# Spreading the output-projection weight preparation around the last attention head's transposes, and re-spacing that head's remaining work in the projection's hook

A Trainium2 kernel in Tile, reviewed for correctness before it was run.

## The reference

~~~python
import math
import jax, jax.numpy as jnp
from jax import lax
import numpy as np
D_MODEL = 1024
BATCH = 1
SEQ = 512
DEPTH = 2
N_EVEN = (DEPTH + 1) // 2
N_ODD = DEPTH // 2
ATTN_HEADS = 4
QK_DIM = 64
V_DIM = 2 * QK_DIM
ATTN_WIDTH = ATTN_HEADS * V_DIM
Q_BLOCK = 128
LRU_WIDTH = D_MODEL // 2
LRU_HEADS = 4
LRU_HEAD_DIM = LRU_WIDTH // LRU_HEADS
CONV_WIDTH = 4
LRU_C = 8.0
LRU_MIN_RAD = 0.9
LRU_MAX_RAD = 0.999
Q_COLS = ATTN_HEADS * 2 * QK_DIM
K_COLS = ATTN_HEADS * 2 * QK_DIM
V_COLS = ATTN_WIDTH
IN_COLS = Q_COLS + K_COLS + V_COLS + 2 * LRU_WIDTH
MIX_WIDTH = ATTN_WIDTH + LRU_WIDTH
FOURIER_GROUPS = 4
FOURIER_GROUP_DIM = D_MODEL // FOURIER_GROUPS
D_FF = -(-8 * D_MODEL // (3 * 256)) * 256
EPS = 1e-6
kernel_name = 'hybrid_diffattn_rglru_fnet_encoder'
def rmsnorm(x, g):
    xf = x.astype(jnp.float32)
    y = xf * lax.rsqrt(jnp.mean(xf * xf, axis=-1, keepdims=True) + EPS) * g.astype(jnp.float32)
    return y.astype(x.dtype)
def alibi_slopes(n_heads):
    return jnp.exp2(-8.0 * jnp.arange(1, n_heads + 1, dtype=jnp.float32) / n_heads)
def diff_attention(q, k, v, lam, lam_init, subln_g):
    B, S = q.shape[0], q.shape[1]
    nb = S // Q_BLOCK
    scale = QK_DIM ** -0.5
    slopes = alibi_slopes(ATTN_HEADS)[None, :, None, None, None]
    kpos = jnp.arange(S)
    qb = q.reshape(B, nb, Q_BLOCK, ATTN_HEADS, 2, QK_DIM).transpose(1, 0, 2, 3, 4, 5)
    def block(args):
        qi, bi = args
        s = jnp.einsum('bqhmd,bkhmd->bhmqk', qi, k,
                       preferred_element_type=jnp.float32) * scale
        qpos = bi * Q_BLOCK + jnp.arange(Q_BLOCK)
        dist = jnp.abs(qpos[:, None] - kpos[None, :]).astype(jnp.float32)
        p = jax.nn.softmax(s - slopes * dist, axis=-1)
        a = p[:, :, 0] - lam * p[:, :, 1]
        return jnp.einsum('bhqk,bkhd->bqhd', a.astype(v.dtype), v)
    o = lax.map(block, (qb, jnp.arange(nb)))
    o = o.transpose(1, 0, 2, 3, 4).reshape(B, S, ATTN_HEADS, V_DIM)
    o = rmsnorm(o, subln_g) * (1.0 - lam_init)
    return o.reshape(B, S, ATTN_WIDTH)
def centred_depthwise_conv(x, w, b):
    C = x.shape[-1]
    pad_l = CONV_WIDTH // 2
    pad_r = CONV_WIDTH - 1 - pad_l
    y = lax.conv_general_dilated(x, w[:, None, :], window_strides=(1,),
                                 padding=[(pad_l, pad_r)],
                                 dimension_numbers=('NWC', 'WIO', 'NWC'),
                                 feature_group_count=C)
    return y + b
def _lin_combine(left, right):
    a1, b1 = left
    a2, b2 = right
    return a1 * a2, a2 * b1 + b2
def rg_lru(x, w_a, b_a, w_i, b_i, lam, reverse):
    B, S, C = x.shape
    xh = x.reshape(B, S, LRU_HEADS, LRU_HEAD_DIM)
    r = jax.nn.sigmoid(jnp.einsum('bshi,hij->bshj', xh, w_a).reshape(B, S, C) + b_a)
    i = jax.nn.sigmoid(jnp.einsum('bshi,hij->bshj', xh, w_i).reshape(B, S, C) + b_i)
    log_a = LRU_C * r.astype(jnp.float32) * jax.nn.log_sigmoid(lam.astype(jnp.float32))
    a = jnp.exp(log_a)
    u = jnp.sqrt(-jnp.expm1(2.0 * log_a)) * (i * x).astype(jnp.float32)
    _, h = lax.associative_scan(_lin_combine, (a, u), axis=1, reverse=reverse)
    return h.astype(x.dtype)
def hybrid_mixer(h, w_in, w_out, lq1, lk1, lq2, lk2, subln_g, conv_w, conv_b,
                 wa, ba, wi, bi, lru_lam, lam_init):
    B, S, _ = h.shape
    z = h @ w_in
    c1 = Q_COLS
    c2 = c1 + K_COLS
    c3 = c2 + V_COLS
    c4 = c3 + LRU_WIDTH
    q, k, v, xr, yg = jnp.split(z, [c1, c2, c3, c4], axis=-1)
    q = q.reshape(B, S, ATTN_HEADS, 2, QK_DIM)
    k = k.reshape(B, S, ATTN_HEADS, 2, QK_DIM)
    v = v.reshape(B, S, ATTN_HEADS, V_DIM)
    lam = (jnp.exp(jnp.sum(lq1.astype(jnp.float32) * lk1.astype(jnp.float32)))
           - jnp.exp(jnp.sum(lq2.astype(jnp.float32) * lk2.astype(jnp.float32)))
           + lam_init)
    attn = diff_attention(q, k, v, lam, lam_init, subln_g)
    xc = centred_depthwise_conv(xr, conv_w, conv_b)
    h_fwd = rg_lru(xc, wa[0], ba[0], wi[0], bi[0], lru_lam[0], False)
    h_bwd = rg_lru(xc, wa[1], ba[1], wi[1], bi[1], lru_lam[1], True)
    rec = (h_fwd + h_bwd) * jax.nn.gelu(yg, approximate=True)
    return jnp.concatenate([attn, rec], axis=-1) @ w_out
def fourier_mixer(h, w):
    B, S, D = h.shape
    g = h.astype(jnp.float32).reshape(B, S, FOURIER_GROUPS, FOURIER_GROUP_DIM)
    f = jnp.fft.fft2(g, axes=(1, 3), norm='ortho').real
    return f.reshape(B, S, D).astype(h.dtype) @ w
def swiglu(h, wg, wu, wd):
    return (jax.nn.silu(h @ wg) * (h @ wu)) @ wd
def setup_inputs(seed: int = 0) -> dict:
    key = jax.random.key(seed)
    ks = jax.random.split(key, 24)
    f32 = jnp.float32
    D = D_MODEL
    nrm = lambda k, shape, s: jax.random.normal(k, shape, f32) * s
    gain = lambda k, shape: 1.0 + 0.05 * jax.random.normal(k, shape, f32)
    rad2 = jax.random.uniform(ks[20], (N_EVEN, 2, LRU_WIDTH), f32,
                              LRU_MIN_RAD ** 2, LRU_MAX_RAD ** 2)
    a0 = jnp.sqrt(rad2)
    return {
        'x': jax.random.normal(ks[0], (BATCH, SEQ, D), f32),
        'ln_mix_pre': gain(ks[1], (DEPTH, D)),
        'ln_mix_post': gain(ks[2], (DEPTH, D)),
        'ln_ffn_pre': gain(ks[3], (DEPTH, D)),
        'ln_ffn_post': gain(ks[4], (DEPTH, D)),
        'w_in': nrm(ks[5], (N_EVEN, D, IN_COLS), D ** -0.5),
        'w_mix_out': nrm(ks[6], (N_EVEN, MIX_WIDTH, D), MIX_WIDTH ** -0.5),
        'lambda_q1': nrm(ks[7], (N_EVEN, QK_DIM), 0.1),
        'lambda_k1': nrm(ks[8], (N_EVEN, QK_DIM), 0.1),
        'lambda_q2': nrm(ks[9], (N_EVEN, QK_DIM), 0.1),
        'lambda_k2': nrm(ks[10], (N_EVEN, QK_DIM), 0.1),
        'attn_subln': gain(ks[11], (N_EVEN, V_DIM)),
        'conv_w': nrm(ks[12], (N_EVEN, CONV_WIDTH, LRU_WIDTH), CONV_WIDTH ** -0.5),
        'conv_b': nrm(ks[13], (N_EVEN, LRU_WIDTH), 0.01),
        'lru_w_a': nrm(ks[14], (N_EVEN, 2, LRU_HEADS, LRU_HEAD_DIM, LRU_HEAD_DIM), LRU_HEAD_DIM ** -0.5),
        'lru_b_a': nrm(ks[15], (N_EVEN, 2, LRU_WIDTH), 0.01),
        'lru_w_i': nrm(ks[16], (N_EVEN, 2, LRU_HEADS, LRU_HEAD_DIM, LRU_HEAD_DIM), LRU_HEAD_DIM ** -0.5),
        'lru_b_i': nrm(ks[17], (N_EVEN, 2, LRU_WIDTH), 0.01),
        'lru_lambda': jnp.log(a0) - jnp.log1p(-a0),
        'w_fourier_out': nrm(ks[18], (N_ODD, D, D), D ** -0.5),
        'w_ffn_gate': nrm(ks[19], (DEPTH, D, D_FF), D ** -0.5),
        'w_ffn_up': nrm(ks[21], (DEPTH, D, D_FF), D ** -0.5),
        'w_ffn_down': nrm(ks[22], (DEPTH, D_FF, D), D_FF ** -0.5),
    }
def reference(x, ln_mix_pre, ln_mix_post, ln_ffn_pre, ln_ffn_post, w_in, w_mix_out,
              lambda_q1, lambda_k1, lambda_q2, lambda_k2, attn_subln, conv_w, conv_b,
              lru_w_a, lru_b_a, lru_w_i, lru_b_i, lru_lambda, w_fourier_out,
              w_ffn_gate, w_ffn_up, w_ffn_down):
    for l in range(DEPTH):
        hn = rmsnorm(x, ln_mix_pre[l])
        if l % 2 == 0:
            e = l // 2
            lam_init = 0.8 - 0.6 * math.exp(-0.3 * l)
            m = hybrid_mixer(hn, w_in[e], w_mix_out[e], lambda_q1[e], lambda_k1[e],
                             lambda_q2[e], lambda_k2[e], attn_subln[e], conv_w[e], conv_b[e],
                             lru_w_a[e], lru_b_a[e], lru_w_i[e], lru_b_i[e], lru_lambda[e],
                             lam_init)
        else:
            m = fourier_mixer(hn, w_fourier_out[l // 2])
        x = x + rmsnorm(m, ln_mix_post[l])
        hn = rmsnorm(x, ln_ffn_pre[l])
        x = x + rmsnorm(swiglu(hn, w_ffn_gate[l], w_ffn_up[l], w_ffn_down[l]), ln_ffn_post[l])
    return x
_drawn_inputs = setup_inputs
def setup_inputs(seed=0):
    import zlib
    import numpy as np
    out = dict(_drawn_inputs(seed))
    spreads = {}
    factors = {'lambda_q2': 5.371,
     'lambda_k2': 26.618,
     'lru_b_a': 51.938,
     'lru_b_i': 31.575,
     'lambda_q1': 64.0,
     'lambda_k1': 64.0}
    for name, (base, spread) in spreads.items():
        noise = np.random.default_rng([zlib.crc32(name.encode()), seed]).standard_normal(out[name].shape)
        drawn = base * np.exp(spread * noise) if base else spread * noise
        out[name] = __import__('jax').numpy.asarray(drawn.astype(out[name].dtype))
    for name, factor in factors.items():
        out[name] = (out[name] * factor).astype(out[name].dtype)
    return out
~~~

## The kernel before

This version passed the check below.

~~~python
import math
from contextlib import ExitStack
import numpy as np
import concourse.bass as bass
import concourse.tile as tile
from concourse import mybir
from concourse._compat import with_exitstack
from concourse.masks import make_identity
F32 = mybir.dt.float32
F32R = mybir.dt.float32r
AF = mybir.ActivationFunctionType
ALU = mybir.AluOpType
AX = mybir.AxisListType
P = 128
D = 1024
S = 512
NT = S // P
KD = D // P
DFF = 2816
NF = DFF // P
HEADS = 4
QK = 64
EPS = 1e-6
LAM_INIT = 0.2
LRU_C = 8.0
NTILE = 33
NRAW = 3
LO_POOL = ()
HI_DVE = (4,5,6)
@with_exitstack
def encoder_kernel(
    ctx: ExitStack,
    tc: tile.TileContext,
    x, ln_mix_pre, ln_mix_post, ln_ffn_pre, ln_ffn_post, w_in, w_mix_out,
    lambda_q1, lambda_k1, lambda_q2, lambda_k2, attn_subln, conv_w, conv_b,
    lru_w_a, lru_b_a, lru_w_i, lru_b_i, lru_lambda, w_fourier_out,
    w_ffn_gate, w_ffn_up, w_ffn_down, alibi, dft_pos, dft_ch,
    out,
):
    nc = tc.nc
    V, A, G, T = nc.vector, nc.scalar, nc.gpsimd, nc.tensor
    const = ctx.enter_context(tc.tile_pool(name="const", bufs=1))
    xpool = ctx.enter_context(tc.tile_pool(name="xpool", bufs=1))
    hpool = ctx.enter_context(tc.tile_pool(name="hpool", bufs=1))
    gpool = ctx.enter_context(tc.tile_pool(name="gpool", bufs=2))
    raws = ctx.enter_context(tc.tile_pool(name="raws", bufs=NRAW))
    tiles = ctx.enter_context(tc.tile_pool(name="tiles", bufs=NTILE))
    small = ctx.enter_context(tc.tile_pool(name="small", bufs=8))
    dram = ctx.enter_context(tc.tile_pool(name="dram", bufs=1, space=bass.MemoryType.DRAM))
    psum = ctx.enter_context(tc.tile_pool(name="psum", bufs=8, space=bass.MemoryType.PSUM))
    uid = [0]
    def nm(s):
        uid[0] += 1
        return f"{s}_{uid[0]}"
    def tile1k(name, dtype=F32):
        return tiles.tile([P, 1024], dtype, name=nm(name), tag="t")
    def pair(name, dtype=F32):
        t_ = tile1k(name, dtype)
        return t_[:, 0:S], t_[:, S:2 * S]
    def bank(name):
        return psum.tile([P, S], F32, name=nm(name), tag="ps")
    def sm(name, n=1):
        return small.tile([P, n], F32, name=nm(name), tag=f"sm{n}")
    def f(ap):
        return ap.bitcast(F32)
    def order_after(ins, others):
        for b in others:
            tc.add_manual_dep(
                ins.ins, b.ins.name,
                mybir.DependencyInfo(mybir.DependencyClass.NoSync, mybir.DependencyReason.DATA),
                reason="order",
            )
    sets = {"name": None, "prev": [], "cur": []}
    def act(out_, in_, func, name, **kw):
        ins = A.activation(out_, in_, func, **kw)
        if sets["name"] != name:
            sets.update(name=name, prev=sets["cur"], cur=[])
        order_after(ins, sets["prev"])
        sets["cur"].append(ins)
        return ins
    def split(hi, lo, src, hi_eng=A, lo_eng=V):
        c = A.copy(hi, src) if hi_eng is A else hi_eng.tensor_copy(hi, src)
        lo_eng.tensor_tensor(out=lo, in0=src, in1=f(hi), op=ALU.subtract)
        return c
    def mm3(ps, l, r, start, stop, **kw):
        T.matmul(ps, lhsT=l[0], rhs=r[0], start=start, stop=False, **kw)
        T.matmul(ps, lhsT=l[0], rhs=r[1], start=False, stop=False, **kw)
        T.matmul(ps, lhsT=l[1], rhs=r[0], start=False, stop=stop, **kw)
    def gbc(ap, l, name, eng=G, after=None):
        g = gpool.tile([P, D], F32, name=nm(name), tag="g")
        d = eng.dma_start(g, ap[l:l + 1, :].broadcast_to([P, D]))
        if after is not None:
            order_after(d, [after])
        return g
    xt = [xpool.tile([P, D], F32, name=f"x{t}", tag=f"x{t}") for t in range(NT)]
    def load_x(t, n=1):
        for i in range(n):
            sl = slice(i * D // n, (i + 1) * D // n)
            nc.sync.dma_start(xt[t][:, sl], x[t * P:(t + 1) * P, sl])
    load_x(0, 2)
    grow = tile1k("grow")[0:1, :]
    nc.scalar.dma_start(grow, ln_mix_pre[0:1, :])
    units = []
    def unit_cols(ap, c0):
        return ("c", ap[:, c0:c0 + 256].rearrange("(kt p) f -> p kt f", p=P))
    def unit_rows(ap, r0):
        return ("r", ap[r0:r0 + 256, :].rearrange("(kt p) f -> p kt f", p=P))
    for u in (4, 5, 6, 7, "lru", 0, 2, 1, 3, 8, 9):
        if u == "lru":
            units.append(("l", None))
        else:
            units.append(unit_cols(w_in, u * 256))
    for u in (0, 2, 3, 1):
        units.append(unit_rows(w_mix_out, u * 256))
    def ffn_units(l):
        for u in range(NF // 2):
            units.append(unit_cols(w_ffn_gate[l], u * 256))
            units.append(unit_cols(w_ffn_up[l], u * 256))
        for u in range(NF // 2):
            units.append(unit_rows(w_ffn_down[l], u * 256))
    ffn_units(0)
    wfold = dram.tile([D, D], F32, name="wfold")
    wlast = dram.tile([P, D], F32, name="wlast")
    for u in range(4):
        units.append(unit_rows(wfold, u * 256))
    ffn_units(1)
    prepped = {}
    emitted = [0]
    consumed = [0]
    def prep_half(after=()):
        i = emitted[0]
        if i >= len(units):
            return
        kind, ap = units[i]
        halves = prepped.setdefault(i, [])
        h = len(halves)
        raw = raws.tile([P, 1024], F32, name=nm("raw"), tag="raw")
        if kind == "c":
            nc.sync.dma_start(raw.rearrange("p (k c) -> p k c", c=256), ap[:, 4 * h:4 * h + 4, :])
        elif kind == "r":
            nc.sync.dma_start(raw, ap[:, h, :])
        else:
            nc.sync.dma_start(raw.rearrange("p (dh j) -> p dh j", j=P),
                              (lru_w_a, lru_w_i)[h].rearrange("d h i j -> i (d h) j"))
        hi, lo = tile1k("whi", F32R), tile1k("wlo", F32R)
        order_after(split(hi, lo, raw, hi_eng=V if i in HI_DVE else A, lo_eng=G if i in LO_POOL else V), after)
        halves.append((hi, lo))
        if h:
            emitted[0] += 1
    rowx = {}
    def row_index(name, base, first):
        ix = const.tile([P, 1], mybir.dt.int32, name="ix" + name)
        G.iota(ix, pattern=[[0, 1]], base=base, channel_multiplier=-1)
        G.memset(ix[0:1, :], first)
        rowx[name] = bass.IndirectOffsetOnAxis(ap=ix, axis=0)
    def gather(tile_, rows_, ix):
        G.indirect_dma_start(out=tile_, out_offset=None, in_=rows_, in_offset=ix)
    def fold_w(g):
        a, b, c = (tile1k("fold") for _ in range(3))
        nc.sync.dma_start(a, w_fourier_out[g * 256:g * 256 + P, :])
        gather(b, w_fourier_out, rowx["w%d" % g])
        G.memset(b[0:1, :], 0.0)
        V.tensor_tensor(out=c, in0=a, in1=b, op=ALU.add)
        V.tensor_tensor(out=a, in0=a, in1=b, op=ALU.subtract)
        for z, w in enumerate((c, a)):
            G.dma_start(wfold[g * 256 + z * P:g * 256 + (z + 1) * P, :], w)
    def fold_last():
        a, b = tile1k("fold"), tile1k("fold", F32R)
        G.memset(a, 0.0)
        for q in range(3):
            nc.sync.dma_start(a[32 * q:32 * q + 4, :], w_fourier_out.rearrange("(g j) d -> g j d", j=256)[:, P, :])
        A.copy(b, a)
        V.tensor_tensor(out=b[32:64, :], in0=a[32:64, :], in1=f(b[32:64, :]), op=ALU.subtract)
        G.dma_start(wlast, f(b))
    def prep_one(after=()):
        prep_half(after)
        prep_half(after)
    last_unit = [len(units)]
    def next_unit(ahead=3):
        i = consumed[0]
        consumed[0] += 1
        while emitted[0] <= i + ahead and emitted[0] < last_unit[0]:
            prep_one()
        return prepped.pop(i)
    def wcol(unit, kt, c0, n):
        hi, lo = unit[kt // 4]
        o = (kt % 4) * 256 + c0
        return hi[:, o:o + n], lo[:, o:o + n]
    ident = const.tile([P, P], F32, name="ident")
    make_identity(nc, ident)
    junk = const.tile([P, S], F32, name="junk")
    for g in range(4):
        row_index("w%d" % g, g * 256 + 256, g * 256)
    row_index("c", 256, 0)
    row_index("d", P, P)
    row_index("oc", S, 256)
    row_index("od", 384, 384)
    mhalf = const.tile([P, 4], F32, name="mhalf")
    V.memset(mhalf, -0.5)
    RD = 1.0 / math.sqrt(D)
    def inv_rms(ssa, ssb):
        m0, m, r = sm("m"), sm("m"), sm("r")
        V.tensor_scalar(out=m0, in0=ssa, scalar1=EPS, scalar2=None, op0=ALU.add)
        V.tensor_tensor(out=m, in0=ssb, in1=m0, op=ALU.add)
        G.tensor_tensor(out=r, in0=m, in1=mhalf[:, 0:1], op=ALU.pow)
        return r
    def pre_stats(t, junk, after=None):
        ss = [sm("ss"), sm("ss")]
        for h in range(2):
            a = A.activation(junk[h], xt[t][:, h * S:(h + 1) * S], AF.Square, scale=RD, accum_out=ss[h])
            if after is not None:
                order_after(a, [after])
        return inv_rms(ss[0], ss[1])
    hn = {}
    def new_hn():
        hn["hi"] = hpool.tile([P, KD, S], F32R, name=nm("hnhi"), tag="hnhi")
        hn["lo"] = hpool.tile([P, KD, S], F32R, name=nm("hnlo"), tag="hnlo")
    def hns(kt, c0=0, n=S):
        return hn["hi"][:, kt, c0:c0 + n], hn["lo"][:, kt, c0:c0 + n]
    xn = {}
    def pre_norm(t, g, after=None):
        xs_ = pair("xn")
        r = pre_stats(t, xs_, after)
        for h in range(2):
            sl = slice(h * S, (h + 1) * S)
            V.scalar_tensor_tensor(out=xs_[h], in0=xt[t][:, sl], scalar=r, in1=g[h] if isinstance(g, list) else g[:, sl], op0=ALU.mult, op1=ALU.mult)
        xn[t] = xs_
    def turn_x(t):
        for h, xh in enumerate(xn.pop(t)):
            pt = bank("pT")
            for k in range(4):
                T.transpose(pt[:, k * P:(k + 1) * P], xh[:, k * P:(k + 1) * P], ident)
            dst = slice(t * P, (t + 1) * P)
            pv = pt.rearrange("p (k c) -> p k c", c=P)
            split(hn["hi"][:, h * 4:h * 4 + 4, dst], hn["lo"][:, h * 4:h * 4 + 4, dst], pv)
    def post_norm_a(ps, g):
        ys = pair("y")
        ss = [sm("ss"), sm("ss")]
        r = None
        for h in range(2):
            sq[0] = A.activation(junk, ps[h], AF.Square, scale=RD, accum_out=ss[h])
            if h:
                r = inv_rms(*ss)
            V.tensor_tensor(out=ys[h], in0=ps[h], in1=g[:, h * S:(h + 1) * S], op=ALU.mult)
        return ys, r
    sq = [None]
    def post_norm_b(t, ys, r):
        for h in range(2):
            sl = slice(h * S, (h + 1) * S)
            V.scalar_tensor_tensor(out=xt[t][:, sl], in0=ys[h], scalar=r, in1=xt[t][:, sl], op0=ALU.mult, op1=ALU.add)
    def post_norm(t, ps, g):
        post_norm_b(t, *post_norm_a(ps, g))
    def proj_tok(ks, lhs, chunk, tail, finish, late=None, hook=None, spare=False):
        ps = [[bank("pj"), bank("pj")] for _ in range(NT)]
        nk = len(ks)
        ws = {}
        ls = {}
        def part(t, h, i):
            if i not in ls:
                ls[i] = lhs(ks[i])
            if i not in ws:
                if not spare:
                    ls[i + 1] = lhs(ks[i + 1])
                ws[i], ws[i + 1] = next_unit(3 if i + 2 < nk else 2)
            mm3(ps[t][h], [a[:, t * P:(t + 1) * P] for a in ls[i]],
                [b[:, h * S:(h + 1) * S] for b in ws[i]], i == 0, i == nk - 1)
        def chunks(ts):
            for i0 in range(0, nk - tail, chunk):
                for t in ts:
                    for i in range(i0, i0 + chunk):
                        for h in range(2):
                            part(t, h, i)
                        if hook:
                            hook()
        chunks(range(NT - spare))
        for t in range(NT):
            seq = [(h, i) for h in range(2) for i in range(nk - tail, nk)]
            if spare and t == 0:
                seq.sort(key=lambda hi: hi[1] == nk - 1)
            for n, (h, i) in enumerate(seq):
                part(t, h, i)
                if hook:
                    hook()
                if late and t >= 2 and n == tail - 1:
                    late(t - 2)
            finish(t, ps[t])
            if spare and t == 0:
                chunks([NT - 1])
        if late:
            deferred.extend((lambda: late(2), lambda: late(3)))
    deferred = []
    def col_tiles(unit_list, consume, halves, late=False):
        if halves:
            pss = [bank("pc") for _ in unit_list]
            for h in range(2):
                for (u, c), ps in zip(unit_list, pss):
                    for kt in range(KD):
                        mm3(ps[:, h * 256:(h + 1) * 256], wcol(u, kt, c, P), hns(kt, h * 256, 256), kt == 0, kt == KD - 1)
                    if deferred and (h == 1 or c == P) and not (late and h == 0):
                        deferred.pop(0)()
                while late and deferred:
                    deferred.pop(0)()
            for i, ps in enumerate(pss):
                consume(i, ps)
        else:
            for i, (u, c) in enumerate(unit_list):
                ps = bank("pc")
                for kt in range(KD):
                    mm3(ps, wcol(u, kt, c, P), hns(kt), kt == 0, kt == KD - 1)
                consume(i, ps)
    vs = []
    def v_part(t, j):
        if j == 0:
            vs.append(bank("pv"))
        ps = vs[t][:, j * 256:(j + 1) * 256]
        for kt in range(KD):
            mm3(ps, hns(kt, t * P, P), wcol(uv[j], kt, 0, 256), kt == 0, kt == KD - 1)
        if j:
            hl = pair("v", F32R)
            split(*hl, vs[t])
            vs[t] = hl
    zeros = tile1k("zeros", F32R)[:, 0:S]
    V.memset(f(zeros), 0.0)
    ones = const.tile([1, P], F32R, name="ones")
    V.memset(f(ones), 1.0)
    pz = bank("pz")
    for n in range(10):
        T.matmul(pz, lhsT=zeros[:, 0:P], rhs=zeros, start=True, stop=True)
    new_hn()
    grows = [tile1k("grow", F32R)[0:1, :] for n in range(2)]
    split(*grows, grow)
    g_pre0 = [bank("pg"), bank("pg")]
    for h in range(2):
        for n in range(2):
            T.matmul(g_pre0[h], lhsT=ones, rhs=grows[n][:, h * S:(h + 1) * S], start=n == 0, stop=n == 1)
    pre_norm(0, g_pre0)
    prep_half()
    load_x(1)
    turn_x(0)
    prep_half()
    load_x(2)
    pre_norm(1, g_pre0)
    load_x(3)
    uv = [next_unit(-1)]
    v_part(0, 0)
    turn_x(1)
    pre_norm(2, g_pre0)
    prep_half()
    v_part(1, 0)
    turn_x(2)
    pre_norm(3, g_pre0)
    prep_half()
    uv.append(next_unit(-1))
    v_part(2, 0)
    turn_x(3)
    v_part(0, 1)
    v_part(3, 0)
    prep_one()
    v_part(1, 1)
    vecs = {}
    row0 = 0
    vrows = const.tile([P, P], F32, name="vrows")
    V.memset(vrows, 0.0)
    for name, ap in (
        ("cw", conv_w[0].rearrange("k (c p) -> (k c) p", p=P)),
        ("cb", conv_b[0].rearrange("(c p) -> c p", p=P)),
        ("ba", lru_b_a[0].rearrange("d (c p) -> (d c) p", p=P)),
        ("bi", lru_b_i[0].rearrange("d (c p) -> (d c) p", p=P)),
        ("lamv", lru_lambda[0].rearrange("d (c p) -> (d c) p", p=P)),
        ("subg", attn_subln[0].rearrange("(c p) -> c p", p=P)),
    ):
        n = ap.shape[0]
        nc.sync.dma_start(vrows[row0:row0 + n, :], ap)
        vecs[name] = (row0, n)
        row0 += n
    lv = const.tile([P, 4, QK], F32, name="lv")
    for n, ap in enumerate((lambda_q1, lambda_k1, lambda_q2, lambda_k2)):
        nc.sync.dma_start(lv[:, n, :], ap[0:1, :].broadcast_to([P, QK]))
    uxr = [next_unit(1), next_unit(0)]
    xc, xcs = [None] * 4, [None] * 4
    vcols = const.tile([P, P], F32, name="vcols")
    cw, cb, ba, bi, lamv, subg = (vcols[:, r:r + n] for r, n in vecs.values())
    def turn_vecs():
        pvec = bank("pvec")
        T.transpose(pvec[:, 0:P], vrows, ident)
        V.tensor_copy(vcols, pvec[:, 0:P])
    xcp = [None] * 2
    def take_xr(c, ps):
        if c % 2 == 0:
            xcp[c // 2] = pair("xc")
        y = xcp[c // 2][c % 2]
        A.activation(y, ps, AF.Identity, bias=cb[:, c:c + 1], scale=cw[:, 8 + c:9 + c])
        for k, (o, i_) in ((0, (slice(2, S), slice(0, S - 2))), (1, (slice(1, S), slice(0, S - 1))), (3, (slice(0, S - 1), slice(1, S)))):
            V.scalar_tensor_tensor(out=y[:, o], in0=ps[:, i_], scalar=cw[:, k * 4 + c:k * 4 + c + 1], in1=y[:, o], op0=ALU.mult, op1=ALU.add)
        xc[c], xcs[c] = y, pair("xcs", F32R)
        split(*xcs[c], y)
    def make_xr(c):
        ps = bank("pxr")
        for kt in range(KD):
            mm3(ps, wcol(uxr[c // 2], kt, (c % 2) * P, P), hns(kt), kt == 0, kt == KD - 1)
        take_xr(c, ps)
    turn_vecs()
    make_xr(0)
    prep_one()
    make_xr(1)
    prep_one()
    lam2 = const.tile([P, 2], F32, name="lam2")
    lj = const.tile([P, QK], F32, name="lj")
    for m in range(2):
        V.tensor_tensor(out=lj, in0=lv[:, 2 * m, :], in1=lv[:, 2 * m + 1, :], op=ALU.mult)
        V.reduce_sum(out=lam2[:, m:m + 1], in_=lj, axis=AX.X)
    elam = const.tile([P, 2], F32, name="elam")
    act(elam, lam2, AF.Exp, "exp")
    nlam = const.tile([P, 1], F32, name="nlam")
    V.scalar_tensor_tensor(out=nlam, in0=elam[:, 0:1], scalar=LAM_INIT, in1=elam[:, 1:2], op0=ALU.add, op1=ALU.subtract)
    V.tensor_scalar(out=nlam, in0=nlam, scalar1=-1.0, scalar2=None, op0=ALU.mult)
    subg2 = const.tile([P, 1], F32, name="subg2")
    V.tensor_scalar(out=subg2, in0=subg, scalar1=1.0 - LAM_INIT, scalar2=None, op0=ALU.mult)
    n8 = [const.tile([P, 8], F32, name=f"n8_{i}") for i in range(6)]
    V.tensor_scalar(out=n8[0], in0=lamv, scalar1=-1.0, scalar2=None, op0=ALU.mult)
    V.tensor_tensor(out=n8[1], in0=lamv, in1=n8[0], op=ALU.max)
    act(n8[2], n8[1], AF.Exp, "exp", scale=-1.0)
    V.tensor_scalar(out=n8[3], in0=n8[2], scalar1=2.0, scalar2=None, op0=ALU.add)
    V.reciprocal(n8[3], n8[3])
    V.tensor_tensor(out=n8[3], in0=n8[2], in1=n8[3], op=ALU.mult)
    V.tensor_tensor(out=n8[4], in0=n8[3], in1=n8[3], op=ALU.mult)
    V.memset(n8[5], 2.0 / 19.0)
    for k in (17, 15, 13, 11, 9, 7, 5, 3, 1):
        V.tensor_tensor(out=n8[5], in0=n8[5], in1=n8[4], op=ALU.mult)
        V.tensor_scalar(out=n8[5], in0=n8[5], scalar1=2.0 / k, scalar2=None, op0=ALU.add)
    V.tensor_tensor(out=n8[5], in0=n8[5], in1=n8[3], op=ALU.mult)
    V.tensor_scalar(out=n8[0], in0=n8[0], scalar1=0.0, scalar2=None, op0=ALU.max)
    V.tensor_tensor(out=n8[5], in0=n8[5], in1=n8[0], op=ALU.add)
    cl = const.tile([P, 8], F32, name="cl")
    clh = const.tile([P, 8], F32, name="clh")
    V.tensor_scalar(out=cl, in0=n8[5], scalar1=-LRU_C, scalar2=None, op0=ALU.mult)
    V.tensor_scalar(out=clh, in0=cl, scalar1=0.5, scalar2=None, op0=ALU.mult)
    ulru = next_unit(0)
    gates = {}
    last_ix = [None]
    def make_gates(c):
        for d in range(2):
            g2 = pair("gate")
            for n, b_ in enumerate((ba, bi)):
                ps = bank("pg")
                o = (d * 4 + c) * P
                mm3(ps, [w[:, o:o + P] for w in ulru[n]], xcs[c], True, True)
                act(g2[n], ps, AF.Sigmoid, "sigmoid", bias=b_[:, d * 4 + c:d * 4 + c + 1])
            last_ix[0] = G.tensor_tensor(out=g2[1], in0=g2[1], in1=xc[c], op=ALU.mult)
            gates[d, c] = g2
    lru_ac = {}
    thp = {}
    def lru_decay(d, c):
        r, ix = gates[d, c]
        if d == 0:
            thp[c] = pair("th")
        j = d * 4 + c
        th = thp[c][d]
        act(th, r, AF.Tanh, "exp", scale=clh[:, j:j + 1])
        act(r, r, AF.Exp, "exp", scale=cl[:, j:j + 1])
        V.scalar_tensor_tensor(out=th, in0=r, scalar=1.0, in1=th, op0=ALU.add, op1=ALU.mult)
        V.tensor_scalar(out=r, in0=th, scalar1=1.0, scalar2=None, op0=ALU.add)
        V.scalar_tensor_tensor(out=th, in0=th, scalar=2.0, in1=th, op0=ALU.add, op1=ALU.mult)
        lru_ac[d, c] = (r, th, ix)
    hsum = [None] * 4
    def lru_root(d, c):
        a_, q, ix = lru_ac[d, c]
        act(q, q, AF.Sqrt, "sqrt", scale=-1.0)
        G.tensor_tensor(out=ix, in0=ix, in1=q, op=ALU.mult)
    def lru_scan(d, c):
        a_, q, u = lru_ac.pop((d, c))
        if d == 0:
            sc = V.tensor_tensor_scan(out=u, data0=a_, data1=u, initial=0.0, op0=ALU.mult, op1=ALU.add)
            hsum[c] = u
        else:
            sc = V.tensor_tensor_scan(out=u[:, ::-1], data0=a_[:, ::-1], data1=u[:, ::-1], initial=0.0, op0=ALU.mult, op1=ALU.add)
        order_after(sc, [last_score[0]])
        if d:
            G.tensor_tensor(out=hsum[c], in0=hsum[c], in1=u, op=ALU.add)
    qks = {}
    bias = {}
    halves = (slice(0, QK), slice(QK, 2 * QK))
    def proj_qk(h0):
        qh = {}
        for z in range(2):
            u = next_unit(1)
            for h in (h0, h0 + 1):
                if z == 0:
                    bias[h] = tile1k("bias")
                    G.dma_start(bias[h][:, 0:896], alibi[h])
                ps = bank("pqk")
                for kt in range(KD):
                    mm3(ps, wcol(u, kt, (h - h0) * P, P), hns(kt), kt == 0, kt == KD - 1)
                    if kt == KD // 2 - 1:
                        yield
                a = pair("qk", F32R)
                split(*a, ps)
                if z == 0:
                    qh[h] = a
                else:
                    qks[h] = (qh[h], a)
                yield
    probs = {}
    sums = {}
    last_score = [None]
    def scores(h, t):
        q_, k_ = qks[h]
        pr = pair("p")
        if t == 0:
            sums[h] = sm("sums", 8)
        s_ = sums[h]
        ps = [bank("psc"), bank("psc")]
        for n, (i, j) in enumerate(((0, 0), (0, 1), (1, 0))):
            for m, sl in enumerate(halves):
                T.matmul(ps[m], lhsT=q_[i][sl, t * P:(t + 1) * P], rhs=k_[j][sl, :], start=n == 0, stop=n == 2)
        for m in range(2):
            mn = sm("mn")
            last_score[0] = V.tensor_tensor_reduce(out=pr[m], in0=ps[m], in1=bias[h][:, 384 - t * P:384 - t * P + S],
                                   op0=ALU.add, op1=ALU.min, scale=-1.0 / math.sqrt(QK), scalar=3.0e38, accum_out=mn)
            act(pr[m], pr[m], AF.Exp, "exp", scale=-1.0, bias=mn, accum_out=s_[:, m * NT + t:m * NT + t + 1])
        c1 = sm("c1")
        V.reciprocal(c1, s_[:, NT + t:NT + t + 1])
        V.scalar_tensor_tensor(out=c1, in0=c1, scalar=nlam, in1=s_[:, t:t + 1], op0=ALU.mult, op1=ALU.mult)
        V.scalar_tensor_tensor(out=pr[0], in0=pr[1], scalar=c1, in1=pr[0], op0=ALU.mult, op1=ALU.add)
        probs[h, t] = pr[0]
    aT = {}
    def turn(h, t):
        a_ = probs.pop((h, t))
        if t % 2 == 0:
            aT[h] = [tile1k("aT", F32R).rearrange("p (k q) -> p k q", q=2 * P) for _ in range(2)]
        pT = bank("paT")
        for kt in range(4):
            T.transpose(pT[:, kt * P:(kt + 1) * P], a_[:, kt * P:(kt + 1) * P], ident)
        split(*[a[:, :, (t % 2) * P:(t % 2 + 1) * P] for a in aT[h]], pT.rearrange("p (k q) -> p k q", q=P))
    poT, oT, pos_, on = {}, {}, {}, {}
    def av(h, j):
        if j == 0:
            poT[h] = bank("poT")
        for kt in range(4):
            mm3(poT[h][:, j * 256:(j + 1) * 256], [b[:, h * P:(h + 1) * P] for b in vs[kt]], [a[:, kt, :] for a in aT[h]], kt == 0, kt == 3)
        if j == 1:
            oT[h] = pair("oT")
            A.copy(oT[h][0], poT[h])
    def norm_o(h):
        po = bank("po")
        for t in range(NT):
            T.transpose(po[:, t * P:(t + 1) * P], oT[h][0][:, t * P:(t + 1) * P], ident)
        o = oT[h][1]
        A.activation(o, po, AF.Square)
        m = sm("m4", 4)
        V.reduce_sum(out=m, in_=o.rearrange("p (t d) -> p t d", d=P), axis=AX.X)
        s2 = sm("s2", 4)
        V.scalar_tensor_tensor(out=s2, in0=sums[h][:, 0:NT], scalar=P * EPS, in1=sums[h][:, 0:NT], op0=ALU.mult, op1=ALU.mult)
        V.tensor_tensor(out=m, in0=m, in1=s2, op=ALU.add)
        V.tensor_scalar(out=m, in0=m, scalar1=1.0 / P, scalar2=None, op0=ALU.mult)
        r = sm("r4", 4)
        G.tensor_tensor(out=r, in0=m, in1=mhalf, op=ALU.pow)
        for t in range(NT):
            A.activation(o[:, t * P:(t + 1) * P], po[:, t * P:(t + 1) * P], AF.Copy, scale=r[:, t:t + 1])
        on[h] = o
    mixT = [None] * 8
    def turn_o(h):
        pT = bank("pmT")
        for t in range(NT):
            T.transpose(pT[:, t * P:(t + 1) * P], on[h][:, t * P:(t + 1) * P], ident)
        hi, lo = mixT[h] = pair("mx", F32R)
        A.activation(hi, pT, AF.Copy, scale=subg2)
        V.scalar_tensor_tensor(out=lo, in0=pT, scalar=subg2, in1=f(hi), op0=ALU.mult, op1=ALU.subtract)
    yg = [None] * 4
    ygp = [None] * 2
    def proj_yg():
        for c in range(4):
            if c % 2 == 0:
                u = next_unit(1)
                ygp[c // 2] = pair("yg")
            ps = bank("pyg")
            for kt in range(KD):
                mm3(ps, wcol(u, kt, (c % 2) * P, P), hns(kt), kt == 0, kt == KD - 1)
                if kt == KD // 2 - 1:
                    yield
            if c < 3:
                A.copy(ygp[c // 2][c % 2], ps)
                ps = ygp[c // 2][c % 2]
            yg[c] = ps
            yield
    def take_yg(c):
        y = ygp[c // 2][c % 2]
        act(y, yg[c], AF.Gelu_apprx_tanh, "gelu")
        V.tensor_tensor(out=y, in0=y, in1=hsum[c], op=ALU.mult)
        mixT[4 + c] = pair("mx", F32R)
        split(*mixT[4 + c], y)
    fill = proj_qk(0)
    make_xr(2)
    make_gates(0)
    make_xr(3)
    make_gates(1)
    v_part(2, 1)
    prep_one()
    make_gates(2)
    make_gates(3)
    lru = [(d, c) for c in range(4) for d in range(2)]
    for dc in lru:
        lru_decay(*dc)
    v_part(3, 1)
    for _ in fill:
        pass
    for dc in lru:
        lru_root(*dc)
    steps = [(h, t) for h in range(HEADS) for t in range(NT)]
    n = len(steps)
    def finish_step(i):
        def step(lag):
            return steps[i - lag] if 0 <= i - lag < n else (None, None)
        h, t = step(3)
        if h is not None and t % 2:
            av(h, t // 2)
        h, t = step(2)
        if h is not None:
            turn(h, t)
        h, t = step(4)
        if t == NT - 1:
            norm_o(h)
        h, t = step(6)
        if t == NT - 1:
            turn_o(h)
    scans = list(lru)
    for i in range(n):
        scores(*steps[i])
        if i % 8 == 0:
            fill = proj_qk(2) if i == 0 else proj_yg()
        next(fill)
        if i % 3 and scans:
            lru_scan(*scans.pop(0))
        finish_step(i)
        if i in (12,15):
            prep_one()
    last = HEADS - 1
    rest = {
        0: lambda: (av(last, 0), turn(last, NT - 2)),
        1: lambda: turn(last, NT - 1),
        3: lambda: turn_o(last - 1),
        4: lambda: av(last, 1),
        5: lambda: norm_o(last),
        15: lambda: turn_o(last),
        2: lambda: (take_yg(0), take_yg(1)),
        6: lambda: (take_yg(2), take_yg(3)),
    }
    count = [0]
    def drain():
        if count[0] in rest:
            rest[count[0]]()
        count[0] += 1
    def ffn(l, after, tail, hook=None, wide=False, early=None):
        gated = [None] * NF
        def consume(i, ps, u):
            fc = 2 * u + (i % 2)
            if i < 2:
                if i == 0:
                    gated[fc], gated[fc + 1] = pair("gated")
                act(gated[fc], ps, AF.Silu, "silu")
            else:
                V.tensor_tensor(out=gated[fc], in0=gated[fc], in1=ps, op=ALU.mult)
        if wide:
            ug, uu, vg = next_unit(2), next_unit(1), next_unit(0)
            col_tiles([(ug, 0), (ug, P), (uu, 0), (uu, P), (vg, 0), (vg, P)],
                      lambda i, ps: consume(i, ps, 0) if i < 4 else consume(i - 4, ps, 1), True, True)
            vu = next_unit(3)
            col_tiles([(vu, 0), (vu, P)], lambda i, ps: consume(i + 2, ps, 1), False)
        for u in range(2 if wide else 0, NF // 2):
            if early:
                early(u)
            ug = next_unit(3 if u else 1)
            uu = next_unit(3 if u else 0)
            col_tiles([(ug, 0), (ug, P), (uu, 0), (uu, P)], lambda i, ps, u=u: consume(i, ps, u), u == 0)
        g = gbc(ln_ffn_post, l, "gpost")
        def lhs(k):
            hl = pair("gs", F32R)
            split(*hl, gated[k])
            return hl
        def finish(t, ps):
            post_norm(t, ps, g)
            after(t)
        proj_tok(range(NF), lhs, 2, tail, finish, hook=hook)
    g_post0 = gbc(ln_mix_post, 0, "gpost", after=last_ix[0])
    g_fpre0 = gbc(ln_ffn_pre, 0, "gpre", after=last_ix[0])
    new_hn()
    def fin0(t, ps):
        post_norm(t, ps, g_post0)
        pre_norm(t, g_fpre0)
    proj_tok((0, 1, 4, 5, 6, 7, 2, 3), lambda k: mixT[k], 2, 6, fin0, turn_x, drain, True)
    hf = [None] * NT
    def pre_norm_tok(t):
        r = pre_stats(t, [junk, junk])
        h = tile1k("h")
        V.tensor_tensor(out=h, in0=xt[t], in1=g_pre1[0], op=ALU.mult)
        hv = h.rearrange("p (g c) -> p g c", c=256)
        w = tile1k("w")
        wv = w.rearrange("p (z g c) -> p z g c", g=4, c=P)
        V.tensor_copy(wv[:, :, :, 0:1].rearrange("p z g c -> p g (z c)"), hv[:, :, 0:256:P])
        V.tensor_tensor(out=wv[:, 0, :, 1:P], in0=hv[:, :, 1:P], in1=hv[:, :, 255:P:-1], op=ALU.add)
        V.tensor_tensor(out=wv[:, 1, :, 1:P], in0=hv[:, :, 1:P], in1=hv[:, :, 255:P:-1], op=ALU.subtract)
        hi = hn["hi"][:, 2 * t:2 * t + 2, :].rearrange("p a b -> p (a b)")
        lo = hn["lo"][:, 2 * t:2 * t + 2, :].rearrange("p a b -> p (a b)")
        for z in range(2):
            sl = slice(z * S, (z + 1) * S)
            A.activation(hi[:, sl], w[:, sl], AF.Copy, scale=r)
            V.scalar_tensor_tensor(out=lo[:, sl], in0=w[:, sl], scalar=r, in1=f(hi[:, sl]), op0=ALU.mult, op1=ALU.subtract)
        hf[t] = (hi, lo)
    g_pre1 = []
    scratch = dram.tile([2 * P, D], F32, name="scratch")
    def after0(t):
        if t == 0:
            new_hn()
        pre_norm_tok(t)
        if t >= 2:
            nc.sync.dma_start(scratch[(t - 2) * P:(t - 1) * P, :], xt[t])
    chT = []
    def chw(i):
        return chT[i // 8][:, (i % 8) * P:(i % 8 + 1) * P]
    def load_ch():
        chT.extend(tile1k("ch", F32R) for _ in range(2))
        for z in range(2):
            for n in range(2):
                G.dma_start(chw(2 * z + n), dft_ch[n, :, z * 256:z * 256 + P])
        G.memset(f(chT[0][:, S:]), 0.0)
        G.memset(f(chT[1]), 0.0)
        for g in range(4):
            G.dma_start(chw(4 + g)[g:g + 1, :], dft_ch[0, 0:1, 512:512 + P])
            for q in range(3):
                G.dma_start(chw(8 + g)[:, 32 * q + g:32 * q + g + 1], dft_ch[0, :, P:P + 1])
            G.dma_start(chw(12)[g:g + 1, g:g + 65:32], dft_ch[0, 0:1, 0:3])
    posT = []
    calls = [0]
    def load_dft():
        calls[0] += 1
        if calls[0] == 8:
            load_ch()
        if calls[0] == 24:
            g_pre1.append(gbc(ln_mix_pre, 1, "gpre"))
        k = len(posT)
        if k < 4 and calls[0] >= 32 + 4 * k:
            posT.append([])
            for z in range(2):
                w = tile1k("pos", F32R)
                G.dma_start(w[:, 0:257], dft_pos[z, k * P:(k + 1) * P, 0:257])
                G.dma_start(w[:, 258:513], dft_pos[z, k * P:(k + 1) * P, 257:512])
                G.memset(f(w[:, 257:258]), 0.0)
                q = sm("q", 2)
                ends = f(w[:, 0:257:256])
                G.tensor_scalar(out=q, in0=ends, scalar1=0.5, scalar2=None, op0=ALU.mult)
                G.tensor_tensor(out=w[:, 0:1], in0=q[:, 0:1], in1=q[:, 1:2], op=ALU.add)
                G.tensor_tensor(out=w[:, 256:257], in0=q[:, 1:2], in1=q[:, 0:1], op=ALU.subtract)
                posT[k].append(w)
    last_unit[0] = len(units) - 4 - NF // 2 * 3
    ffn(0, after0, 6, load_dft, early=lambda u: fold_w(u - 1) if 0 < u < 5 else fold_last() if u == 5 else None)
    last_unit[0] = len(units)
    prep_one()
    xr = [xt[1], xpool.tile([P, D], F32, name=nm("x2"), tag="x2"), xpool.tile([P, D], F32, name=nm("x3"), tag="x3"), xt[0]]
    ups = {}
    def pos_dft(g, ts):
        if g not in ups:
            ups[g] = bank("put")
        ps = ups[g]
        for t in ts:
            for z, (r0, o0, n) in enumerate(((0, 0, 258), (257, 256, 256))):
                o = (z * 4 + g) * P
                mm3(ps[:, o0:o0 + n], [a[:, o:o + P] for a in hf[t]], [a[:, r0:r0 + n] for a in posT[t]],
                    t == 0 and z == 0, t == 3 and z == 1, skip_group_check=True)
    def pos_rest(ts):
        if "r" not in ups:
            ups["r"] = bank("put")
        ps = ups["r"]
        for t in ts:
            mm3(ps[0:4, 0:258], [a[:, S:2 * S:P] for a in hf[t]],
                [a[:, 0:258] for a in posT[t]], t == 0, t == 3)
    uts = {}
    def take_u(g):
        uts[g] = pair("u", F32R)
        split(*uts[g], ups[g])
    for g in range(4):
        pos_dft(g, (0, 1, 2))
    pos_rest((0, 1, 2))
    pos_rest((3,))
    uts["r"] = pair("u", F32R)
    split(*[a[0:4, 0:258] for a in uts["r"]], ups["r"][0:4, 0:258])
    for g in range(4):
        pos_dft(g, (3,))
        take_u(g)
    prep_one()
    feo = hpool.tile([P, 16, 256], F32R, name=nm("feo"), tag="hnhi")
    rows_ = hpool.tile([P, 4, D], F32R, name=nm("rows"), tag="hnlo")
    wr, fr = rows_[:, 0, :], rows_[:, 1, 0:258]
    ends = rows_[:, 2, 0:4], rows_[:, 2, 4:8]
    G.dma_start(f(wr), wlast)
    fe, fo = [None] * 4, [None] * 4
    def ch_dft(g):
        pe, po = bank("pe"), bank("po")
        ut, ur = uts[g], uts["r"]
        mm3(pe[:, 0:258], (chw(0), chw(1)), [a[:, 0:258] for a in ut], True, False)
        for a in ur:
            T.matmul(pe[:, 0:258], lhsT=chw(4 + g)[0:4, :], rhs=a[0:4, 0:258], start=False, stop=a is ur[1])
        mm3(po[:, 0:256], (chw(2), chw(3)), [a[:, 256:512] for a in ut], True, True)
        eo = feo[:, 4 * g:4 * g + 4, :]
        e, o = fe[g], fo[g] = (eo[:, 0, :], eo[:, 1, :]), (eo[:, 2, :], eo[:, 3, :])
        split(*e, pe[:, 0:256])
        split(*[a[:, g:g + 1] for a in ends], pe[:, 256:257])
        for a in o:
            G.memset(f(a[:, 0:1]), 0.0)
        split(*[a[:, 1:256] for a in o], po[:, 1:256])
    def ch_rest():
        ps = bank("pe")
        n = 0
        for g in (0, 1, 2, 3, "r"):
            for a in uts[g]:
                k = 4 if g == "r" else P
                T.matmul(ps[:, 0:258], lhsT=chw(12 if g == "r" else 8 + g)[0:k, :], rhs=a[0:k, 0:258], start=n == 0, stop=n == 9)
                n += 1
        A.copy(fr, ps[:, 0:258])
        V.tensor_tensor(out=fr[64:P, :], in0=ps[64:P, 0:258], in1=f(fr[64:P, :]), op=ALU.subtract)
    for g in range(4):
        ch_dft(g)
    ch_rest()
    gather(xr[1], scratch, rowx["d"])
    gather(xr[2], scratch, rowx["c"])
    g_post1 = gbc(ln_mix_post, 1, "gpost")
    g_fpre1 = gbc(ln_ffn_pre, 1, "gpre")
    xt[:] = xr
    prep_one()
    prep_one()
    wf = [next_unit(-1) for g in range(4)]
    prep_one()
    psm = [[[bank("pm"), bank("pm")] for _ in range(2)] for _ in range(2)]
    def map_part(i, h, g):
        sl = slice(i * P, (i + 1) * P)
        d = slice(h * S, (h + 1) * S)
        ps = psm[i]
        mm3(ps[0][h], [a[:, sl] for a in fe[g]], [a[:, d] for a in wf[g][0]], g == 0, False)
        mm3(ps[1][h], [a[:, sl] for a in fo[g]], [a[:, d] for a in wf[g][1]], g == 0, g == 3)
    def map_rest(i, h):
        sl = slice(i * P, (i + 1) * P)
        d = slice(h * S, (h + 1) * S)
        T.matmul(psm[i][0][h], lhsT=fr[:, sl], rhs=wr[:, d], start=False, stop=True)
    def map_row(h):
        d = slice(h * S, (h + 1) * S)
        row = psm[0][1][h][0:1, :]
        T.matmul(row, lhsT=fr[:, 256:257], rhs=wr[:, d], start=False, stop=False)
        for g in range(4):
            mm3(row, [a[:, g:g + 1] for a in ends], [a[:, d] for a in wf[g][0]], False, False)
    def map_out(i):
        ts, ys = pair("yt"), pair("y")
        for h in range(2):
            copied[0] = A.copy(ts[h], psm[i][1][h])
        halves = []
        for z in (0, 1) if i else (1, 0):
            for h in range(2):
                V.tensor_tensor(out=ys[h], in0=psm[i][0][h], in1=ts[h], op=ALU.add if z else ALU.subtract)
            halves.append(((3 - z, z)[i], *post_norm_a(ys, g_post1)))
            ys = ts
        if i:
            prep_one(copied)
        for t, yg, r in halves:
            post_norm_b(t, yg, r)
        for t, yg, r in halves:
            pre_norm(t, g_fpre1, after=sq[0])
    copied = [None]
    for i in (1, 0):
        for g in range(4):
            for h in range(2):
                if g == 3 and i == 0:
                    map_row(h)
                map_part(i, h, g)
        for h in range(2):
            map_rest(i, h)
        if i == 0:
            new_hn()
            turn_x(0)
            turn_x(1)
        map_out(i)
    deferred.extend((lambda: turn_x(2), lambda: turn_x(3)))
    def after1(t):
        if t in (1, 2):
            G.indirect_dma_start(out=out, out_offset=rowx[("od", "oc")[t - 1]], in_=xt[t], in_offset=None)
            return
        r = (P, None, None, 0)[t]
        for h, q in enumerate((nc.sync, A)):
            q.dma_start(out[r:r + P, h * S:(h + 1) * S], xt[t][:, h * S:(h + 1) * S])
    ffn(1, after1, 4, wide=True)
_INS = ['x', 'ln_mix_pre', 'ln_mix_post', 'ln_ffn_pre', 'ln_ffn_post', 'w_in', 'w_mix_out',
        'lambda_q1', 'lambda_k1', 'lambda_q2', 'lambda_k2', 'attn_subln', 'conv_w', 'conv_b',
        'lru_w_a', 'lru_b_a', 'lru_w_i', 'lru_b_i', 'lru_lambda', 'w_fourier_out',
        'w_ffn_gate', 'w_ffn_up', 'w_ffn_down']
_SQUEEZE = {'x', 'w_in', 'w_mix_out', 'lru_w_a', 'lru_w_i', 'w_fourier_out'}
def _parts(a):
    def r12(v):
        m, e = np.frexp(v)
        return np.ldexp(np.rint(m * 4096.0) / 4096.0, e)
    hi = r12(a)
    lo = r12(a - hi)
    return np.stack([hi, lo]).astype(np.float32)
def _constants():
    p = np.arange(P)[:, None]
    u = np.arange(896)[None, :]
    slopes = 2.0 ** (-8.0 * np.arange(1, HEADS + 1) / HEADS)
    alibi = (-math.sqrt(QK) * slopes[:, None, None] * np.abs(p - (u - 384))).astype(np.float32)
    s = np.arange(S)
    ang = 2.0 * np.pi * ((s[:, None] * s[None, :]) % S) / S
    pos = np.empty((S, S))
    pos[:, :256] = np.cos(ang[:, :256])
    pos[:, 256] = np.cos(ang[:, 256])
    pos[:, 257:] = np.sin(ang[:, 1:256])
    pos /= math.sqrt(S)
    c = np.arange(256)
    angc = 2.0 * np.pi * ((c[:, None] * c[None, :]) % 256) / 256
    chm = np.stack([np.cos(angc), np.sin(angc)]) / 16.0
    chm = chm.reshape(2, 2, P, 256).transpose(2, 1, 0, 3).reshape(P, 1024)
    return {'alibi': alibi, 'dft_pos': _parts(pos), 'dft_ch': _parts(chm)}
def kernel(**inputs):
    import concourse.bacc as _bacc
    import concourse.tile as _tile
    from concourse.bass_utils import run_bass_kernel_spmd as _run
    nc = _bacc.Bacc("TRN2", target_bir_lowering=False, num_devices=1)
    arrays, args = {}, []
    given = {}
    for name in _INS:
        a = np.ascontiguousarray(inputs[name])
        if name in _SQUEEZE:
            a = a.reshape(a.shape[1:])
        given[name] = a
    given.update(_constants())
    for name, a in given.items():
        arrays[f"in_{name}_dram"] = a
        args.append(nc.dram_tensor(f"in_{name}_dram", a.shape, mybir.dt.from_np(a.dtype), kind="ExternalInput").ap())
    args.append(nc.dram_tensor("out_0_dram", (S, D), F32, kind="ExternalOutput").ap())
    with _tile.TileContext(nc) as tc:
        encoder_kernel(tc, *args)
    r = _run(nc, [arrays], core_ids=[0])
    return r.results[0]["out_0_dram"].reshape(1, S, D)
~~~

## The change

The weight splits for the mixer output projection share the scalar engine with the copies that evacuate the transposed attention probabilities. The change records the latest such copy in `turned` and orders the weight splits behind it, both at the end of the score loop and inside `proj_tok`. It also issues one unit's preparation in halves at steps 13 and 14. The last head's leftover attention work is redistributed over the first two hook calls, so that the transpose for query tile 2 starts before the first half of its value product.

~~~diff
--- before.py
+++ after.py
@@ -175,13 +175,13 @@
     def prep_one(after=()):
         prep_half(after)
         prep_half(after)
     last_unit = [len(units)]
-    def next_unit(ahead=3):
+    def next_unit(ahead=3, after=()):
         i = consumed[0]
         consumed[0] += 1
         while emitted[0] <= i + ahead and emitted[0] < last_unit[0]:
-            prep_one()
+            prep_one(after)
         return prepped.pop(i)
     def wcol(unit, kt, c0, n):
         hi, lo = unit[kt // 4]
         o = (kt % 4) * 256 + c0
@@ -249,9 +249,9 @@
             sl = slice(h * S, (h + 1) * S)
             V.scalar_tensor_tensor(out=xt[t][:, sl], in0=ys[h], scalar=r, in1=xt[t][:, sl], op0=ALU.mult, op1=ALU.add)
     def post_norm(t, ps, g):
         post_norm_b(t, *post_norm_a(ps, g))
-    def proj_tok(ks, lhs, chunk, tail, finish, late=None, hook=None, spare=False):
+    def proj_tok(ks, lhs, chunk, tail, finish, late=None, hook=None, spare=False, behind=()):
         ps = [[bank("pj"), bank("pj")] for _ in range(NT)]
         nk = len(ks)
         ws = {}
         ls = {}
@@ -260,9 +260,9 @@
                 ls[i] = lhs(ks[i])
             if i not in ws:
                 if not spare:
                     ls[i + 1] = lhs(ks[i + 1])
-                ws[i], ws[i + 1] = next_unit(3 if i + 2 < nk else 2)
+                ws[i], ws[i + 1] = next_unit(3 if i + 2 < nk else 2, behind)
             mm3(ps[t][h], [a[:, t * P:(t + 1) * P] for a in ls[i]],
                 [b[:, h * S:(h + 1) * S] for b in ws[i]], i == 0, i == nk - 1)
         def chunks(ts):
             for i0 in range(0, nk - tail, chunk):
@@ -523,16 +523,17 @@
         V.scalar_tensor_tensor(out=c1, in0=c1, scalar=nlam, in1=s_[:, t:t + 1], op0=ALU.mult, op1=ALU.mult)
         V.scalar_tensor_tensor(out=pr[0], in0=pr[1], scalar=c1, in1=pr[0], op0=ALU.mult, op1=ALU.add)
         probs[h, t] = pr[0]
     aT = {}
+    turned = []
     def turn(h, t):
         a_ = probs.pop((h, t))
         if t % 2 == 0:
             aT[h] = [tile1k("aT", F32R).rearrange("p (k q) -> p k q", q=2 * P) for _ in range(2)]
         pT = bank("paT")
         for kt in range(4):
             T.transpose(pT[:, kt * P:(kt + 1) * P], a_[:, kt * P:(kt + 1) * P], ident)
-        split(*[a[:, :, (t % 2) * P:(t % 2 + 1) * P] for a in aT[h]], pT.rearrange("p (k q) -> p k q", q=P))
+        turned[:] = [split(*[a[:, :, (t % 2) * P:(t % 2 + 1) * P] for a in aT[h]], pT.rearrange("p (k q) -> p k q", q=P))]
     poT, oT, pos_, on = {}, {}, {}, {}
     def av(h, j):
         if j == 0:
             poT[h] = bank("poT")
@@ -631,14 +632,16 @@
         next(fill)
         if i % 3 and scans:
             lru_scan(*scans.pop(0))
         finish_step(i)
-        if i in (12,15):
-            prep_one()
+        if i in (13, 14):
+            prep_half(turned)
+        if i == 15:
+            prep_one(turned)
     last = HEADS - 1
     rest = {
-        0: lambda: (av(last, 0), turn(last, NT - 2)),
-        1: lambda: turn(last, NT - 1),
+        0: lambda: turn(last, NT - 2),
+        1: lambda: (av(last, 0), turn(last, NT - 1)),
         3: lambda: turn_o(last - 1),
         4: lambda: av(last, 1),
         5: lambda: norm_o(last),
         15: lambda: turn_o(last),
@@ -686,9 +689,9 @@
     new_hn()
     def fin0(t, ps):
         post_norm(t, ps, g_post0)
         pre_norm(t, g_fpre0)
-    proj_tok((0, 1, 4, 5, 6, 7, 2, 3), lambda k: mixT[k], 2, 6, fin0, turn_x, drain, True)
+    proj_tok((0, 1, 4, 5, 6, 7, 2, 3), lambda k: mixT[k], 2, 6, fin0, turn_x, drain, True, turned)
     hf = [None] * NT
     def pre_norm_tok(t):
         r = pre_stats(t, [junk, junk])
         h = tile1k("h")
~~~

## The check

The check is the build for the chip, then a run in the instruction-level simulator with its race detector on. The run must end, and the outputs must be finite and agree with the reference within bounds. The ways it can end:

A. it passes
B. a data race: two accesses to the same memory (SBUF, PSUM or DRAM) that nothing orders, a PSUM bank conflict among them
C. a semaphore race: a wait that different increments can meet, or an increment or clear that is not ordered with a wait and can change what the wait sees
D. deadlock or hang: instructions wait on each other for ever, whether the build finds the cycle, the simulator stops, or the run times out
E. NaN or inf turns up in an output or on the way
F. wrong values: finite, but they differ from the reference by more than the check allows
G. a read of memory that was never written or still holds another tile's data, or an access out of bounds
H. the build refuses the kernel: no space, an operand or instruction that the hardware rules do not allow, or a check of the builder such as low-precision accumulation
I. the chip stops the program with an error

## The review, before the run

**Manual orderings.** `turned[:] = [split(...)]` holds the instruction returned by `A.copy`, because `split` returns `c`. `prep_half` passes it to `order_after`, so every edge points to an instruction created earlier. `HI_DVE = (4,5,6)` touches only units 4 to 6, while the units prepared here are 12 and later. Both ends are therefore on the scalar engine, and a NoSync edge suffices. The list is mutated in place, so `behind=turned` in `proj_tok` sees the current copy. Safe.

**Unit bookkeeping.** `proj_yg` calls `next_unit(1)` for unit 10 at step 12, which emits unit 11. Steps 13 and 14 then emit the two halves of unit 12, and step 15 emits unit 13. No `next_unit` falls between the two halves. The first `next_unit(3, behind)` in `proj_tok` emits unit 14. The counts match the earlier version.

**Raw and tile slots.** Preparation moves later or stays, so pressure at steps 12 to 15 does not rise. The new edges point backwards in program order and close no cycle with slot releases.

**PSUM.** By hook 1 the live banks are two `pj`, `pyg` for channel 3, `poT` and `paT`, which is within eight. `poT[3]` is still evacuated by `av(last, 1)` at hook 4. Safe.

**Last head's leftovers, the least trusted place.** The entries are now
`0: lambda: turn(last, NT - 2)` and `1: lambda: (av(last, 0), turn(last, NT - 1))`.

`finish_step(15)` sees lag 3 as step 12, which is (3, 0). That is even, so no `av` runs. Lag 2 is (3, 1), so `turn(3, 1)` runs. On leaving the loop, `aT[3]` therefore holds the finished transposes for query tiles 0 and 1, and `av(3, 0)` is still owed.

Hook 0 now runs `turn(3, 2)` first. `NT - 2` is 2, so `if t % 2 == 0:` executes and `aT[h] = [tile1k("aT", F32R)...]` rebinds `aT[3]` to two fresh tiles. The finished pair can no longer be reached through the dict. `turn(3, 2)` then writes only columns `(t % 2) * P:(t % 2 + 1) * P`, which is 0:128 of each 256-column group.

Hook 1 runs `av(3, 0)`. It reads `[a[:, kt, :] for a in aT[h]]`, all 256 columns for `kt` 0 to 3, from the fresh pair. Columns 128:256 are written only by `turn(3, 3)`, which comes after `av` in the same tuple. Tile's dependency tracking follows program order, so nothing makes the matmul wait for that later write.

Half of each moving operand, hi and lo alike, is therefore unwritten in its tile. Tag `t` has 33 slots and has been recycled many times by now, so those bytes belong to an earlier tile. The simulator refuses such a read.

Inside the score loop the hazard is avoided, because `finish_step` calls `av(h, t // 2)` at lag 3 before `turn` at lag 2. At the step where `turn(h, 2)` runs, `av(h, 0)` has already been emitted. The old hook 0, `(av(last, 0), turn(last, NT - 2))`, kept that order.

Even if the read were allowed, the result would be wrong. Head 3's queries 0 to 127 would receive query tile 2's probabilities, and queries 128 to 255 would receive leftovers.

**Race or deadlock instead?** The later write by `turn(3, 3)` is an ordinary write-after-read that Tile orders. The orphaned pair has only its writers as accessors and releases early. Neither competes with the unwritten read.

**Shapes, dtypes, numerics.** These are unchanged elsewhere, and no new operand forms appear.

Chances: A 3%, B 1%, C 1%, D 2%, E 4%, F 5%, G 82%, H 1%, I 1%.

Forecast: G

## The result

The version read memory that it had not written, or went out of bounds.

~~~text
RuntimeError: Attempt to read data for sbuf tensor aT_367_1944 (id: 294) accessed memory that's potentially conflicting with
  - aT_326_1829 (line 56, id: 266)
~~~

## The repair

A later version passed the same check. Against the failing version:

~~~diff
--- before.py
+++ after.py
@@ -639,14 +639,12 @@
             prep_one(turned)
     last = HEADS - 1
     rest = {
-        0: lambda: turn(last, NT - 2),
-        1: lambda: (av(last, 0), turn(last, NT - 1)),
+        1: lambda: (av(last, 0), turn(last, NT - 2)),
+        2: lambda: (turn(last, NT - 1), take_yg(0), take_yg(1)),
         3: lambda: turn_o(last - 1),
-        4: lambda: av(last, 1),
-        5: lambda: norm_o(last),
+        5: lambda: av(last, 1),
+        6: lambda: (norm_o(last), take_yg(2), take_yg(3)),
         15: lambda: turn_o(last),
-        2: lambda: (take_yg(0), take_yg(1)),
-        6: lambda: (take_yg(2), take_yg(3)),
     }
     count = [0]
     def drain():
~~~

## Why

**The fault.** It lies in two lines of the changed hook table:

`0: lambda: turn(last, NT - 2),`
`1: lambda: (av(last, 0), turn(last, NT - 1)),`

When the score loop ends, `finish_step(15)` has run `turn(3, 1)`. `aT[3]` then holds query tiles 0 and 1, and `av(3, 0)` is still owed.

Hook 0 runs `turn(3, 2)`. Because 2 is even, `if t % 2 == 0:` replaces `aT[h]` with a fresh pair. Only columns 0:128 of each 256-column group are written. The finished pair has lost its only name, so its last accessors are the splits of `turn(3, 1)`, and Tile may release its slots.

Hook 1 runs `av(3, 0)` first. `[a[:, kt, :] for a in aT[h]]` takes all 256 columns of the fresh pair. Columns 128:256 are written by `turn(3, 3)`, which is later in the same tuple.

**The message.** `nm` numbers names in code order, so the two tiles can be placed by counting names from the first `aT` of `turn(3, 0)` to the first `aT` of `turn(3, 2)`:

- the `aT` pair and `paT` of `turn(3, 0)`: 3
- `prep_half` at step 14: 3
- `scores` at step 15: 6
- `paT` of `turn(3, 1)`: 1
- `norm_o(2)`: 4
- `prep_one` at step 15: 6
- two `gbc` tiles: 2
- `new_hn`: 2
- the `pj` banks: 8
- preparation of unit 14: 6

The sum is 41, and 367 − 326 is 41. So `aT_326` is the orphaned tile of head 3 at the same place in its pair as `aT_367`. The new tile landed on bytes of the tile that `av(3, 0)` should have read, and the simulator refused the part not yet overwritten. The other reads of these tiles are the subtractions in `split`, which touch columns just copied, and `av(3, 1)`, which comes after `turn(3, 3)`.

**The repair.** `1: lambda: (av(last, 0), turn(last, NT - 2)),` removes the fault. The product is emitted while `aT[3]` still names the finished pair, and that read keeps the pair's slots until it is done. `turn(last, NT - 1)` at hook 2 still precedes `av(last, 1)` at hook 5, so the second pair is whole when it is read. This is a cure: the product again has the right operand.

Moving `av(last, 1)` from 4 to 5 and `norm_o(last)` from 5 to 6 is not needed for this fault. With the second transpose at hook 2, a product at hook 4 would also follow it (not run). The `take_yg` calls keep hooks 2 and 6 and are only merged into other entries.

The rest of the change has nothing to do with the failure: `turned`, `behind`, the `after` argument of `next_unit` and the halves at steps 13 and 14. The repair leaves all of it in place and passes. The smallest repair is the old entry `(av(last, 0), turn(last, NT - 2))` at hook 0, with `turn(last, NT - 1)` alone at hook 1. That order passed in the earlier version, but together with the new orderings it was not run.

**Hi or lo.** The message does not say which part was refused, but counting names from the start of the kernel gives 326 to the first `aT` of `turn(3, 0)`. Both tiles are therefore hi parts, which agrees with `mm3` multiplying by `r[0]` first.

## On a chip

By the code, a chip would do harm silently: `av(3, 0)` would multiply query tile 2's probabilities into the output columns of query tile 0, and would read columns 128:256 of each group, which nothing had yet written for this tile. The result would be wrong attention for head 3, probably finite, with nothing to stop the program. No chip run is shown.

## The review in hindsight

The review was right. The deciding step was to list what `finish_step(15)` leaves owed and then see that `turn(3, 2)` "rebinds `aT[3]` to two fresh tiles" before `av(3, 0)` reads it. It then compared the 256 columns read with the 128 written.

The review's count of two `pj` banks holds: `hook()` is called once for each `i`, so hook 1 runs after the parts for `t` = 0 alone. One detail was loose.

The review said only that the unwritten bytes "belong to an earlier tile". Counting the names `nm` hands out shows that for the tile in the message the earlier tile is the orphaned one. Its columns 128:256 held query tile 1, so the "leftovers" predicted for queries 128 to 255 may have been the proper values there. Queries 0 to 127 would still have been wrong.

## What to carry to other kernels

When work is moved between entries of a schedule table, list the state each entry finds and leaves, above all dictionary entries that a call rebinds. A producer that rebinds a name to a fresh tile on even trips must not run before the last consumer that reads the old one through that name. Tile orders the accesses it is given in code order, so it cannot repair a read that names the wrong tile. Compare the columns a consumer reads with the columns written so far.
